# A change to a kernel

A Trainium2 kernel in raw Bass. Each change is traced through the code before it is run; then its result is given, and at the end why.

## The inputs

From the reference program:

~~~python
D_MODEL = 1024
BATCH = 1
SEQ = 256
DEPTH = 2
HG_HEADS = 4
HG_DK = 128
HG_DV = 128
HG_F = HG_HEADS * HG_DK
HG_V = HG_HEADS * HG_DV
HG_CHUNK = 64
SB_HEADS = 8
SB_DH = 64
SB_W = SB_HEADS * SB_DH
SB_BLOCK = 128
PEER_HEADS = 8
PEER_NKEYS = 128
PEER_N = PEER_NKEYS * PEER_NKEYS
PEER_DKEY = 128
PEER_TOPK = 16
PEER_TOK_BLOCK = 16
DN_ALPHA = (2.0 * DEPTH) ** 0.25
DN_BETA = (8.0 * DEPTH) ** -0.25
LN_EPS = 1e-5
RMS_EPS = 1e-6
IN_SIZES = (HG_F, HG_F, HG_V, HG_V, SB_W, SB_W, SB_W, D_MODEL, D_MODEL)
IN_WIDTH = sum(IN_SIZES)
IN_SPLITS = tuple(int(s) for s in np.cumsum(IN_SIZES)[:-1])
GRID_W = 64
CTX_LEN = 256
N_MIXERS = 2
N_HEADS = 16
N_KV_HEADS = 4
HEAD_DIM = D_MODEL // N_HEADS
GROUP = N_HEADS // N_KV_HEADS
Q_DIM = N_HEADS * HEAD_DIM
KV_DIM = N_KV_HEADS * HEAD_DIM
WINDOW = 128
BLOCK = 128
ROPE_THETA = 10000.0
ROPE_QUARTER = HEAD_DIM // 4
CONV_WIDTH = 3
D_FF = 2816
N_MOD = 9
NEG_INF = -1e30
HALF_STEP = 0.5
_drawn_inputs = setup_inputs
def setup_inputs(seed=0):
    out = dict(first_inputs(seed))
    for name, value in second_inputs(seed + 1).items():
        if name != "x":
            out[name + "_2"] = value
    return out
def setup_inputs(seed=0):
    import zlib
    import numpy as np
    out = dict(_drawn_inputs(seed))
    spreads = {}
    factors = {'b_ada': 4.563, 'lb_logits': 8.0, 'hg_norm_g': 32.316, 'attn_sink_2': 8.0}
    for name, (base, spread) in spreads.items():
        noise = np.random.default_rng([zlib.crc32(name.encode()), seed]).standard_normal(out[name].shape)
        drawn = base * np.exp(spread * noise) if base else spread * noise
        out[name] = jnp.asarray(drawn.astype(out[name].dtype))
    for name, factor in factors.items():
        out[name] = (out[name] * factor).astype(out[name].dtype)
    return out
~~~

## The kernel

This version passes the check below. Parts that the changes do not touch are left out, as marked.

~~~python
import math
from contextlib import ExitStack
import numpy as np
import concourse.bass as bass
from concourse import mybir
F32 = mybir.dt.float32
U32 = mybir.dt.uint32
F32R = mybir.dt.float32r
ALU = mybir.AluOpType
ACT = mybir.ActivationFunctionType
AX_X = mybir.AxisListType.X
P = 128
D = 1024
KC = D // P
SEQ = 256
TT = SEQ // P
DEPTH = 2
DN_ALPHA = (2.0 * DEPTH) ** 0.25
# ... lines 19 to 22 left out
SB_DH = 64
PEER_HEADS = 8
TOPK = 16
# ... lines 26 to 28 left out
D_FF = 2816
FC = D_FF // P
HD = 64
# ... lines 32 to 34 left out
QUARTERS = 4
# ... lines 36 to 45 left out
        self.sem = sem
        self.base = 0
    def at(self, k):
        return self.base + k
# ... lines 50 to 52 left out
    def tick(self, ins):
        ins.then_inc(self.count.sem, 1)
        self.n += 1
        self.count.base = self.n
    def wait(self):
        self.eng.wait_ge(self.count.sem, self.n)
    def link(self, ins):
        self.tick(ins)
        self.wait()
# ... lines 62 to 84 left out
        self.name, self.n, self.each, self.cols, self.last = name, n, chunks, cols, last
        self.source, self.split, self.first, self.index = source, split, first, index
# ... lines 87 to 99 left out
    def add(self, name, n, chunks, cols, source, split=True, last=None):
        assert n >= 2
        first = sum(g.n for g in self.groups)
# ... lines 103 to 107 left out
    def end(self):
        self.now += 1
    def group(self, after=0):
        at = self.now + after
# ... lines 112 to 124 left out
        at = g.starts(t, 2 * half)
# ... lines 126 to 140 left out
        left = n - f - 2
        done = f + 2
# ... lines 143 to 162 left out
    def split_hi(self, act, tile, quarters=range(QUARTERS)):
        if tile is None:
            return
        g, t, parity, turn = tile
# ... lines 167 to 173 left out
    def split_lo(self, dve, tile, quarters=range(QUARTERS)):
        if tile is None:
            return
        g, t, parity, _ = tile
# ... lines 178 to 186 left out
        parity, at = g.place(j, turn)
# ... lines 188 to 203 left out
        first, step = cols.start // 512, cols.step // 512
# ... lines 205 to 212 left out
DOWN_TILES = 6
def down_tiles(w):
    def source(t, c0, c1):
        unit, at = 2 * t + c0 // 4, c0 % 4
# ... lines 217 to 222 left out
def _build(nc, ctx, a, out):
    def sb(name, shape, dt=F32):
        return ctx.enter_context(nc.sbuf_tensor(name, shape, dt))
    def signal(name):
        return Signal(ctx.enter_context(nc.semaphore(name)))
# ... lines 228 to 230 left out
    x_tok = sb("x_tok", [P, TT, D])
    z_tok = sb("z_tok", [P, TT, D])
    y_tok = sb("y_tok", [P, TT, D])
    hT_hi = sb("hT_hi", [P, KC, SEQ], F32R)
    hT_lo = sb("hT_lo", [P, KC, SEQ], F32R)
    hT = (hT_hi, hT_lo)
    ident = sb("ident", [P, P])
    tri = sb("tri", [P, P])
    before = sb("before", [P, P])
# ... lines 240 to 246 left out
    adacol = sb("adacol", [P, DEPTH, 48])
    modcol = sb("modcol", [P, DEPTH, 72, 2])
    scol = sb("scol", [P, KC])
    bcol = sb("bcol", [P, KC])
    lbcol = sb("lbcol", [P, DEPTH, 2, HG_HEADS])
    stat = sb("stat", [P, 64])
    eps = sb("eps", [P, 1])
    ln_eps = sb("ln_eps", [P, 1])
    rows = sb("rows", [P, 3, D])
    context_kT = sb("context_kT", [P, 4, SEQ])
    context_v = sb("context_v", [P, TT, NKV * HD])
    ps = ctx.enter_context(nc.psum_tensor("ps", [P, 4, 1024], F32))
    arena, parts, side = None, None, None
# ... lines 260 to 262 left out
    def begin_parts(name, size, dt=F32R, side_size=0):
# ... lines 264 to 266 left out
        if side_size:
            side = inner.enter_context(nc.sbuf_tensor(f"side_{name}", [P, side_size], F32))
        parts = None
        if size:
            parts = inner.enter_context(nc.sbuf_tensor(f"parts_{name}", [P, size], dt))
    def begin_stretch(name, arena_size, parts_size, side_size=0):
# ... lines 273 to 275 left out
        arena = outer.enter_context(nc.sbuf_tensor(f"arena_{name}", [P, arena_size], F32))
# ... lines 277 to 279 left out
        at, out_ = 0, []
# ... lines 281 to 296 left out
    vec_step = signal("vec_step")
    act_step = signal("act_step")
    loaded = signal("loaded")
# ... lines 300 to 302 left out
    vec_ready = signal("vec_ready")
    act_ready = signal("act_ready")
    cols_ready = signal("cols_ready")
    halves_landed = [ctx.enter_context(nc.semaphore(f"half_landed_{k}")) for k in range(4)]
    GR = 8
    row_landed = [signal(f"rows_landed_{s}") for s in range(GR)]
    row_used = signal("row_used")
    turned = signal("turned")
# ... lines 311 to 329 left out
    expd = signal("exponentials_made")
    normalised = signal("normalised")
# ... lines 332 to 338 stand in the diff
    hidden_made = signal("hidden_made")
    merged = signal("merged")
    merged_rounded = signal("merged_rounded")
    merged_split = signal("merged_split")
    ln_variance = signal("ln_variance_made")
    ln_rooted = signal("ln_rooted")
    x_renewed = signal("x_renewed")
# ... lines 346 to 356 left out
    x_rooted = signal("x_rooted")
    x_normed = signal("x_normed")
    pair_turned = signal("pair_turned")
    pair_modulated = signal("pair_modulated")
    pair_split = signal("pair_split")
    gate_columns_made = signal("gate_columns_made")
    gate_row_made = signal("gate_row_made")
    gate_row_kept = signal("gate_row_kept")
# ... lines 365 to 367 left out
    weights = WeightStream(raw, w_hi, w_lo, halves_landed, hi_made, lo_made, used, whole_used)
# ... lines 369 to 402 left out
        at = MOD_BESIDE * l
# ... lines 404 to 424 left out
    V_BMOD = 0
    V_LB, V_HGG = 0, 8
    V_NG, V_CW = 16, 112
    V_LNG, V_LNB = 80, 72
# ... lines 429 to 461 left out
        def _(pe):
            pe.wait_ge(loaded.sem, loaded.base)
            for g, n in enumerate(group_rows):
                pe.transpose(ps[:, 0, g * P:g * P + n], vrows[0:n, g, :], ident[0:n, 0:n]) \
                    .then_inc(pe_done.sem, 1)
        @block.scalar
        def _(act):
            act.wait_ge(vec_ready.sem, vec_ready.at(1))
            for k, at in enumerate((V_C, V_C2, V_CCTX)):
                ins = act.activation(cond[:, :, k], vcol[:, 0, at:at + 8], ACT.Silu)
            ins.then_inc(act_ready.sem, 1)
# ... lines 473 to 499 left out
        def _(act):
            s = Steps(act, act_step)
            s.link(act.activation(lbcol[:, 1, 0, :], lbcol[:, 1, 0, :], ACT.Sigmoid, scale=-1.0))
        @block.vector
        def _(dve):
            dve.wait_ge(act_step.sem, act_step.base)
            for l in range(DEPTH):
                dve.tensor_scalar(lbcol[:, l, 1, :], lbcol[:, l, 0, :], -1.0, 1.0,
                                  ALU.mult, ALU.add)
# ... lines 509 to 523 left out
    def project_features(pe, t, bank, x_parts, j=None, turn=None, arrive=None):
        g = weights.group()
        last = sum(g.each) - 1
        if j is None:
            j, turn = t % 2, t // 2
        for start, n, parts in weights.sections(pe, t, j, turn):
# ... lines 530 to 539 left out
        for start, n, parts in weights.sections(pe, t, t % 2, t // 2):
# ... lines 541 to 549 left out
        last = sum(g.each) - 1
        for start, n, parts in weights.sections(pe, t, t % 2, t // 2):
# ... lines 552 to 584 left out
        dst, bias = adacol[:, l, :], vcol[:, 0, V_BADA + 48 * l:V_BADA + 48 * (l + 1)]
        row = arena[:, 0:1024].rearrange("k (u n) -> k u n", u=2)
        weights.begin(f"ada{l}")
        ahead = weights.first_tile(weights.group(1))
        with nc.Block(no_gpsimd_drain=True) as block:
            @block.sync
            def _(sp):
                weights.feed(sp)
# ... lines 593 to 633 left out
    def modulated_features(src, scale, shift, full, gain=None):
        normed = y_tok
# ... lines 636 to 694 left out
    def context_norm(scale, shift, gain, full, experts, heads):
        normed = y_tok
        with nc.Block(no_gpsimd_drain=True) as block:
# ... lines 698 to 725 left out
            def _(dve):
# ... lines 727 to 731 left out
                dve.reciprocal(stat[:, 4:6], stat[:, 2:4]).then_inc(vec_ready.sem, 1)
# ... lines 733 to 739 left out
    def broadcast_row(pe, column, unit):
        for c in range(KC):
            mm = pe.matmul(ps[:, unit, c * P:(c + 1) * P], column(c).to_broadcast([P, P]), ident[:],
                           start=True, stop=True)
        return mm
    def input_projection(l, qa, sg, km, ia, ga, qb, kb, vb, B, cleared):
# ... lines 746 to 749 left out
        with nc.Block(no_gpsimd_drain=True) as block:
            @block.sync
            def _(sp):
                weights.feed(sp)
# ... lines 754 to 762 left out
            def _(act):
                for t in range(n):
                    split_ahead(act=act, tile=(t, t % 2, t // 2))
                    if t == 1:
                        product_wait(act, t)
                        act.activation(sg.rearrange("p h t -> p (h t)"), ps[:, t % 2, :], ACT.Sigmoid)
                        act.activation(km.rearrange("p h t -> p (h t)"), ps[:, t % 2, :],
                                       ACT.Sigmoid, scale=-1.0).then_inc(unit_free[t % 2].sem, 1)
# ... lines 771 to 780 left out
            def _(dve):
                def scale_gates():
# ... lines 783 to 785 left out
                                          ALU.mult)
                    for h in range(HG_HEADS):
# ... lines 788 to 793 stand in the diff
                    split_ahead(dve=dve, tile=(t, t % 2, t // 2))
                    if t == 1:
# ... lines 796 to 824 left out
            def _(sp):
                weights.feed(sp)
            @block.tensor
            def _(pe):
                for t in range(4):
                    unit_wait(pe, t % 2, t // 2)
                    project_features(pe, t, blocks_of(t % 2), hT)
# ... lines 832 to 839 left out
            def _(dve):
                for t in range(4):
                    split_ahead(dve=dve, tile=(t, t % 2, t // 2))
# ... lines 843 to 912 left out
        def end(self):
            for signal_ in (sb_scored, sb_logged, sb_lost, sb_summed, sb_left, sb_weighed, sb_valued,
                            sb_kept):
                signal_.base += self.GROUPS
# ... lines 917 to 920 left out
        ahead = weights.first_tile(weights.group(1))
        with nc.Block(no_gpsimd_drain=True) as block:
            @block.sync
            def _(sp):
                beside.feed(sp)
# ... lines 926 to 1118 left out
        def _(sp):
            load_rows(sp, l, 0)
            weights.feed(sp)
# ... lines 1122 to 1178 left out
        gain, offset = ln_cols(V_LNG, 1, l, 0), ln_cols(V_LNB, 2, l, 0)
        normed = y_tok
        @block.sync
        def _(sp):
            weights.feed(sp)
# ... lines 1184 to 1282 left out
    def ln_cols(at, group, l, k):
        first = at + (2 * l + k) * KC
        return vcol[:, group, first:first + KC]
# ... lines 1286 to 1405 left out
        def end_phase(self):
            self.first += self.tiles
            for signal_ in (mod_rows, mod_turned, mod_copied):
                signal_.base += self.tiles
            if self.first == weights.group().n:
                weights.end()
# ... lines 1412 to 1443 left out
    def peer_select(l, sc, best, bestf, cand, pos, p12, eq, sel, index, gate):
# ... lines 1445 to 1461 left out
        pairs = weights.group().n // 2
        tiles, mod_tensor, mod_scalar = modulation_programs(
            l, rows[:, 0, :].rearrange("k (u n) -> k u n", u=2))
        with nc.Block(no_gpsimd_drain=True) as block:
            @block.sync
            def _(sp):
                weights.feed(sp)
            @block.tensor
            def _(pe):
                mod_tensor(pe)
            @block.scalar
            def _(act):
                for t in range(TT):
                    mod_scalar(act, t * (pairs // 2), pairs if t else pairs // 2)
                    act.wait_ge(vec_ready.sem, vec_ready.at(t + 1))
                    act.activation(gate[:, t], gate[:, t], ACT.Exp).then_inc(act_ready.sem, 1)
            @block.vector
            def _(dve):
                v = Steps(dve, vec_step)
                for t in range(TT):
# ... lines 1482 to 1500 left out
                    v.wait()
# ... lines 1502 to 1528 left out
                    dve.tensor_tensor(top, top, m, ALU.subtract).then_inc(vec_ready.sem, 1)
# ... lines 1530 to 1536 left out
                dst, bias = modcol[:, l, 72 - 4 * tiles:], vcol[:, 1 + l, V_BMOD + 72 - 4 * tiles:V_BMOD + 72]
# ... lines 1538 to 1543 left out
        mod_turned.base += tiles
        weights.end()
    HEADS = 2 * TT * PEER_HEADS
# ... lines 1547 to 1557 stand in the diff
            self.helped = HEADS // 2 if l else HEADS - 5
# ... lines 1559 to 1567 stand in the diff
            end = HEADS * TOPK
            upto = min(end, (self.done + heads) * TOPK + GR)
            at = self.fetched
            half_way = end // 2
            for slot in range(at, upto):
                left = slot - GR
                if left < 0:
                    gp.wait_ge(row_used.sem, row_used.at(slot + 1))
                elif self.by_tensor(left):
                    gp.wait_ge(row_summed.sem, row_summed.at(self.tensor_before(left) + 1))
                else:
                    gp.wait_ge(row_used.sem, row_used.at(GR + self.vector_before(left) + 1))
                k = slot % half_way
                gp.indirect_dma_start(
                    self.grow[:, slot % GR, :], None, self.tables[slot // half_way],
                    bass.IndirectOffsetOnAxis(ap=self.index[:, k:k + 1], axis=0)) \
                  .then_inc(row_landed[slot % GR].sem, 16)
            self.fetched = upto
        def enter_tile(self, dve, q):
            up, t = q // (HEADS // 2), q // PEER_HEADS % TT
            dve.wait_ge(row_used.sem, row_used.at(GR + self.vector_before(q * TOPK)))
# ... lines 1589 to 1612 stand in the diff
                        + row_landed[k % GR].at(16 * (q * TOPK // GR + k // GR + 1)))
        def use(self, dve, head, first, last, turn=0):
            q = self.done + head
            up = q // (HEADS // 2)
            each = TOPK - SHARED if q >= self.helped else TOPK
# ... lines 1618 to 1622 left out
            if first == 0 and up:
                dve.wait_ge(row_used.sem, turn * each + row_used.at(GR + self.vector_before(q * TOPK)))
                dve.tensor_copy(self.cell, self.acts[:, at]).then_inc(dots_kept.sem, 1)
                dve.wait_ge(dots_kept.sem, turn + dots_kept.at(q + 2))
            for k in range(first, last):
                slot = q * TOPK + k
# ... lines 1629 to 1632 left out
                if up:
                    dve.wait_ge(row_used.sem,
                                turn * each + row_used.at(GR + self.vector_before(slot)))
                    dve.scalar_tensor_tensor(out=self.tile, in0=row, scalar=cell,
                                             in1=self.tile, op0=ALU.mult, op1=ALU.add) \
                       .then_inc(row_used.sem, 1)
                else:
                    dve.tensor_tensor_reduce(row, row, self.tile, 1.0, 0.0,
                                             ALU.mult, ALU.add, cell).then_inc(row_used.sem, 1)
            if last == TOPK and not up:
                dve.wait_ge(row_used.sem, turn * TOPK + row_used.at(GR + (q + 1) * TOPK))
                dve.tensor_copy(self.acts[:, at], self.cell).then_inc(dots_kept.sem, 1)
        def end_phase(self, heads):
            self.done += heads
        def shared_cells(self, act, q, turn):
            at = bass.ds(turn * TOPK + q % (HEADS // 2) * TOPK, TOPK)
            before = self.tensor_before(q * TOPK)
            if before or not isinstance(turn, int):
                act.wait_ge(row_summed.sem, turn * SHARED + row_summed.at(before))
# ... lines 1652 to 1665 stand in the diff
                    cols = slice(half * 512, (half + 1) * 512)
                    mm = pe.matmul(ps[:, t, cols], self.diagonals[:, r, :],
                                   self.grow[:, k % GR, cols], start=opens and r == 0, stop=True,
                                   skip_group_check=True)
                mm.then_inc(row_summed.sem, 1)
        def alone(self, heads):
            pieces = []
            head = 0
            while head < heads:
# ... lines 1675 to 1681 stand in the diff
                def _(dve):
                    for head, n in pieces:
                        if (self.done + head) % PEER_HEADS == 0:
# ... lines 1685 to 1707 stand in the diff
            with nc.Block(no_gpsimd_drain=True) as block:
                @block.scalar
                def _(act):
                    act.activation(self.acts, self.acts, ACT.Gelu).then_inc(act_ready.sem, 1)
                @block.vector
                def _(dve):
                    v = Steps(dve, vec_step)
                    dve.wait_ge(act_ready.sem, act_ready.at(1))
                    v.link(dve.tensor_tensor(self.acts, self.acts,
                                             self.gate.rearrange("p t h k -> p (t h k)"), ALU.mult))
            act_ready.base += 1
        def end(self):
            assert self.done == HEADS
            row_used.base += self.vector_before(HEADS * TOPK)
            row_summed.base += self.tensor_before(HEADS * TOPK)
# ... lines 1723 to 1729 stand in the diff
        if experts is not None:
# ... lines 1731 to 1765 stand in the diff
            @block.sync
            def _(sp):
                weights.feed(sp)
            fetching(block, experts, heads)
            @block.tensor
            def _(pe):
                def tile(t, j, turn):
                    unit_wait(pe, j, turn)
                    project_features(pe, t, blocks_of(j), h, j, turn)
                in_pairs(11, pe, tile)
# ... lines 1776 to 1798 left out
    def token_gate_up(block, name, hff, silu, prod, entry):
        weights.begin(f"gu_{name}")
        @block.sync
        def _(sp):
            weights.feed(sp)
# ... lines 1804 to 1843 left out
    def gate_columns(dve, gate, gain, weight):
        dve.scalar_tensor_tensor(out=bcol[:], in0=gate, scalar=weight, in1=gain,
                                 op0=ALU.mult, op1=ALU.mult).then_inc(gate_columns_made.sem, 1)
# ... lines 1847 to 1855 left out
        normed = y_tok
# ... lines 1857 to 1941 left out
    def load_root_table(act):
        act.activation(stat[:, 60:61], eps[:], ACT.Sqrt)
# ... lines 1944 to 1962 left out
        cols = slice(g * width, (g + 1) * width)
# ... lines 1964 to 1984 left out
        parts = [h.rearrange("p (c t) -> p c t", t=SEQ) for h in hff]
        with nc.Block(no_gpsimd_drain=True) as block:
            @block.sync
            def _(sp):
                weights.feed(sp)
# ... lines 1990 to 2005 left out
            def _(dve):
                gate_columns(dve, *row)
                for t in range(DOWN_TILES):
                    if t // 2 < heads:
                        experts.use(dve, t // 2, 8 * (t % 2), 8 * (t % 2) + 8)
# ... lines 2011 to 2019 left out
        parts = [h.rearrange("p (c t) -> p c t", t=SEQ) for h in hff]
        last = DOWN_TILES - 1
        made = hidden_made.base - 11
        @block.sync
        def _(sp):
            weights.feed(sp)
        @block.tensor
        def _(pe):
            for t in range(DOWN_TILES):
                if t < 3:
                    pe.wait_ge(hidden_made.sem, made + min(11, 4 * t + 4))
                project_down(pe, t, parts, 2)
# ... lines 2032 to 2059 left out
            def _(sp):
                weights.feed(sp)
            fetching(block, experts, heads)
            @block.tensor
            def _(pe):
                gate_row(pe)
                for t in range(2):
                    unit_wait(pe, t, 0)
                    project_tokens(pe, t, tiles_of(t), h)
            @block.scalar
            def _(act):
                for t in range(2):
                    split_ahead(act=act, tile=(t, t, 0))
                    copy_tile(act, t)
                    squares(act, t, 512)
            @block.vector
            def _(dve):
                gate_columns(dve, *row)
                for t in range(2):
                    split_ahead(dve=dve, tile=(t, t, 0))
                    experts.use(dve, 0, 8 * t, 8 * t + 8)
# ... lines 2081 to 2085 left out
    def token_out(block, name, h, ready=None):
        weights.begin(name)
        @block.sync
        def _(sp):
            weights.feed(sp)
        @block.tensor
        def _(pe):
            for t in range(2):
                project_tokens(pe, t, tiles_of(2 + t), h, arrive=None if t else ready)
        @block.scalar
        def _(act):
            load_root_table(act)
            for t in range(2):
                split_ahead(act=act, tile=(t, t, 0), quarters=range(HI_EARLY if t else QUARTERS))
                product_wait(act, t)
                keep_squares(act, 2 + t, t, 512)
        @block.vector
        def _(dve):
            for t in range(2):
                split_ahead(dve=dve, tile=(t, t, 0), quarters=range(LO_EARLY if t else QUARTERS))
                product_wait(dve, t)
                keep_gated(dve, 2 + t, t, 512)
# ... lines 2108 to 2110 left out
    def context_add(parts_y, experts, heads):
        with nc.Block(no_gpsimd_drain=True) as block:
            fetching(block, experts, heads)
            @block.scalar
            def _(act):
                act.wait_ge(vec_ready.sem, vec_ready.at(1))
                act.activation(stat[:, 2:4], stat[:, 0:2], ACT.Sqrt, bias=eps[:], scale=1.0 / D) \
                   .then_inc(act_ready.sem, 1)
            @block.vector
            def _(dve):
                v = Steps(dve, vec_step)
                sums = stat[:, 32:40].rearrange("p (t g) -> p t g", g=4)[:, :, 0:parts_y]
                dve.tensor_reduce(stat[:, 0:2], sums, AX_X, ALU.add).then_inc(vec_ready.sem, 1)
# ... lines 2124 to 2138 left out
            def _(act):
                root_of_sums(act)
            @block.vector
            def _(dve):
                sum_squares(dve, parts_y)
                add_scaled(dve, Steps(dve, vec_step))
# ... lines 2145 to 2152 left out
    def mod_cols(l, k, s):
        return modcol[:, l, k * KC:(k + 1) * KC, s]
    def gain_cols(l, k):
        at = V_NG + (l * 6 + k) * KC
        return vcol[:, 3, at:at + KC]
# ... lines 2158 to 2160 left out
    def enter(parts_y, l, k, gain, weight):
        (full,) = carve((KC, SEQ))
        return token_norm(parts_y, mod_cols(l, k + 1, 0), lambda c: modcol[:, l, k * KC + c, 0:1],
                          gain_cols(l, gain), full,
                          (mod_cols(l, k + 2, 0), gain_cols(l, gain + 1), weight))
    def ffn(name, parts_y, l, k, gain):
        begin_stretch(f"ffn_{name}", 2048, 2 * D_FF * TT)
# ... lines 2168 to 2174 stand in the diff
        h, hff = carve((KC, SEQ), (D_FF * TT,), of=parts)
        silu = rows[:, 0, :].rearrange("p (u n) -> p u n", u=2)
        context_norm_in(l, k, gain, h, experts, heads[0])
        gate_up(name, (h,), (hff,), silu, experts, heads[1])
        down(name, (hff,), experts, heads[2], (mod_cols(l, k + 2, 1), gain_cols(l, gain + 1), 0.5))
# ... lines 2180 to 2183 left out
        at = V_CW + k * KC + c
# ... lines 2185 to 2189 left out
            def _(sp):
                weights.feed(sp)
            fetching(block, experts, heads)
            @block.tensor
            def _(pe):
                for t in range(6):
                    unit_wait(pe, t % 2, t // 2)
                    project_features(pe, t, blocks_of(t % 2), h)
# ... lines 2198 to 2244 left out
        pieces = (slice(0, 4), slice(4, 6), slice(6, 8))
        FIRST = 4
        @block.sync
        def _(sp):
            weights.feed(sp)
        arrive, row_kept = entry(block)
        @block.tensor
        def _(pe):
            for t in range(6):
                unit_wait(pe, t % 2, t // 2)
                if t == 1:
                    row_kept(pe)
                project_features(pe, t, blocks_of(t % 2), hT, arrive=None if t else arrive)
# ... lines 2258 to 2363 left out
    def rotate(dve, v, t, heads, out_, src, cos, sin, tmp, halves=(0, 1)):
# ... lines 2365 to 2380 left out
            def _(sp):
                weights.feed(sp)
# ... lines 2383 to 2394 left out
            def _(act):
                for t in range(2):
                    split_ahead(act=act, tile=(t, t, 0))
# ... lines 2398 to 2511 left out
    def window_attention(block, qkT, rot, rotate_late, kzT, vx, vz, s, pT, band, sink, less_sink):
        STAGES = NQ
        first_tile = weights.first_tile(weights.group())
        late = ps[:, 3, 512:1024]
# ... lines 2516 to 2613 left out
        def _(dve):
# ... lines 2615 to 2626 left out
            def normalise(k):
# ... lines 2628 to 2635 left out
            def keep_sums(k):
# ... lines 2637 to 2639 left out
                src = ps[:, 3, pair % 2 * 512:(pair % 2 + 1) * 512]
                v.link(dve.tensor_copy(hi, src))
                dve.tensor_tensor(lo, src, hi.bitcast(F32), ALU.subtract) \
                   .then_inc(cols_ready.sem, 1)
# ... lines 2644 to 2668 left out
        def ready(pe, pair):
            pe.wait_ge(cols_ready.sem, features + pair + 1)
        return ready
    ada_modulation(0)
    for l in range(DEPTH):
        begin_stretch(f"layer{l}", 11264, 4096, 1024)
        (qa, sg, km, ia, ga, qb, kb, vb, work) = carve(
# ... lines 2676 to 2683 stand in the diff
        o = y_tok[:, 0, :].rearrange("p (t n) -> p t n", t=TT)
        weights.begin(f"beside{l}")
        at = 4 * ADA_FIRST
# ... lines 2687 to 2694 left out
        Y, L, S = [ap[:, 0:2 * StickBreaking.WIDTH].rearrange("p (n w) -> p n w", n=2)
                   for ap in (sg.rearrange("p h t -> p (h t)"), y_tok[:, 0, :], y_tok[:, 1, :])]
# ... lines 2697 to 2699 left out
        _, gates = carve((4096,), (2 * KC, SEQ))
        gate_projection(l, gates)
        hf_tok, index, gate, small, rest = carve((TT, D), (TT, PEER_HEADS, TOPK),
# ... lines 2703 to 2725 left out
        experts = Experts(l, hf_tok, flat_index, gate, grow, acts, small)
# ... lines 2727 to 2730 left out
        else:
            context_ffn("z10", 1, 0, 0, experts, (1, 5, 3, 1))
            h, kz = carve((KC, SEQ), (TT, 2 * NKV, HD), of=parts)
            context_norm_in(1, 3, 2, h, experts, 1)
# ... lines 2735 to 2744 stand in the diff
    begin_stretch("attention", 14592, 0)
    entry = enter(left, 1, 3, 2, 1.0)
    scores, qk, rot, vx, qkT, cos, sin, tmp, band, sink, less_sink, pT = carve(
# ... lines 2748 to 2819 left out
~~~

## The check

Each version is built for the chip and then run in the instruction-level simulator with its race detector on. The run must end, and the outputs must be finite and agree with the reference within bounds. A version can fail by a data race, a semaphore race, a deadlock, NaN or inf, wrong values, a read of memory that it has not written, or a refusal by the build. The simulator fills memory that was never written with NaN and refuses most reads of bytes that still belong to an earlier tile.

## Change 1, to the kernel above

~~~diff
--- before.py
+++ after.py
@@ -332,7 +332,7 @@
     summed = signal("summed")
     dots_kept = signal("dots_kept")
     cells_kept = signal("cells_kept")
-    sum_kept = signal("sum_kept")
+    gate_used = signal("gate_row_used")
     diagonal_made = signal("diagonal_made")
     row_summed = signal("row_summed_by_tensor")
     tile_in_psum = signal("tile_in_psum")
@@ -788,6 +788,8 @@
                         ins = dve.tensor_scalar(sg[:, h, :], sg[:, h, :], lbcol[:, l, 1, h:h + 1],
                                                 lbcol[:, l, 0, h:h + 1], ALU.mult, ALU.add)
                     ins.then_inc(forget_scaled.sem, 1)
+                if l:
+                    renew(dve, Steps(dve, vec_step), 1)
                 for ap in cleared:
                     dve.memset(ap, 0.0)
                 for t in range(n):
@@ -1547,11 +1549,14 @@
     EXPERT_UNIT = 2
     SHARE = 4
     SHARED = TOPK // SHARE
+    SHARED_AT = 1
     class Experts:
         def __init__(self, l, hf_tok, index, gate, grow, acts, small):
             self.hf_tok, self.index, self.gate, self.grow, self.acts = hf_tok, index, gate, grow, acts
             self.y = hf_tok
             self.tile = ps[:, EXPERT_UNIT, :]
+            self.own_last = l > 0
+            self.last_tile = ps[:, EXPERT_UNIT + 1, :] if self.own_last else self.tile
             self.tables = [a[name].rearrange("l n d -> (l n) d") for name in ("peer_u", "peer_v")]
             self.cell = small[:, 32:48]
             self.done, self.fetched = 0, 0
@@ -1559,9 +1564,9 @@
             self.cells = small[:, 48:64]
             self.diagonals = parts[:, 0:SHARED * P].rearrange("p (r n) -> p r n", r=SHARED)
         def by_tensor(self, slot):
-            return slot // TOPK >= self.helped and slot % SHARE == SHARE - 1
+            return slot // TOPK >= self.helped and slot % SHARE == SHARED_AT
         def tensor_before(self, slot):
-            return max(0, slot - self.helped * TOPK) // SHARE
+            return max(0, slot - self.helped * TOPK + SHARE - 1 - SHARED_AT) // SHARE
         def vector_before(self, slot):
             return slot - self.tensor_before(slot)
         def fetch(self, gp, heads):
@@ -1589,24 +1594,18 @@
             n = q // PEER_HEADS
             if not up:
                 ins = dve.tensor_copy(self.tile, self.hf_tok[:, t, :])
+            elif t and self.own_last:
+                dve.wait_ge(gate_row_kept.sem, gate_row_kept.at(1))
+                self.tile = self.last_tile
+                ins = dve.memset(self.tile, 0.0)
             else:
                 if t:
-                    self.keep_sum(dve, t - 1, q)
+                    dve.tensor_copy(self.y[:, t - 1, :], self.tile).then_inc(tile_in_psum.sem, 1)
                     dve.wait_ge(tile_in_psum.sem, tile_in_psum.at(n + 1))
                     n += 1
                 ins = dve.memset(self.tile, 0.0)
             ins.then_inc(tile_in_psum.sem, 1)
             dve.wait_ge(tile_in_psum.sem, tile_in_psum.at(n + 1))
-        def keep_sum(self, dve, t, q):
-            if q > self.helped:
-                dve.wait_ge(row_summed.sem, row_summed.at(self.tensor_before(q * TOPK)))
-                dve.tensor_copy(self.y[:, t, :], self.tile).then_inc(sum_kept.sem, 1)
-                sum_kept.base += 1
-                dve.wait_ge(sum_kept.sem, sum_kept.at(0))
-                ins = dve.tensor_tensor(self.y[:, t, :], self.y[:, t, :], ps[:, t, :], ALU.add)
-            else:
-                ins = dve.tensor_copy(self.y[:, t, :], self.tile)
-            ins.then_inc(tile_in_psum.sem, 1)
         def landed(self, eng, q, k, turn):
             eng.wait_ge(row_landed[k % GR].sem,
                         turn * (16 * TOPK // GR)
@@ -1652,14 +1651,13 @@
             act.copy(self.cells, self.acts[:, at]).then_inc(cells_kept.sem, 1)
             act.wait_ge(cells_kept.sem, turn + cells_kept.at(q - self.helped + 1))
             for r in range(SHARED):
-                k = r * SHARE + SHARE - 1
+                k = r * SHARE + SHARED_AT
                 act.activation(self.diagonals[:, r, :], ident[:], ACT.Copy,
                                scale=self.cells[:, k:k + 1]).then_inc(diagonal_made.sem, 1)
-        def shared_rows(self, pe, q, turn):
-            opens = isinstance(turn, int)
+        def shared_rows(self, pe, q, turn, opens):
             t, before = q // PEER_HEADS % TT, self.tensor_before(q * TOPK)
             for r in range(SHARED):
-                k = r * SHARE + SHARE - 1
+                k = r * SHARE + SHARED_AT
                 pe.wait_ge(diagonal_made.sem, turn * SHARED + diagonal_made.at(before + r + 1))
                 self.landed(pe, q, k, turn)
                 for half in range(2):
@@ -1675,7 +1673,6 @@
                 n = min(heads - head, PEER_HEADS - (self.done + head) % PEER_HEADS)
                 pieces.append((head, n))
                 head += n
-            helped = self.done >= self.helped
             with nc.Block(no_gpsimd_drain=True) as block:
                 fetching(block, self, heads)
                 @block.vector
@@ -1685,23 +1682,6 @@
                             self.enter_tile(dve, self.done + head)
                         with dve.Fori(0, n) as i:
                             self.use(dve, head, 0, TOPK, i)
-                    if helped:
-                        dve.wait_ge(row_used.sem,
-                                    row_used.at(GR + self.vector_before(HEADS * TOPK)))
-                        self.keep_sum(dve, TT - 1, HEADS)
-                if helped:
-                    @block.scalar
-                    def _(act):
-                        for head, n in pieces:
-                            self.shared_cells(act, self.done + head, 0)
-                            with act.Fori(1, n) as i:
-                                self.shared_cells(act, self.done + head, i)
-                    @block.tensor
-                    def _(pe):
-                        for head, n in pieces:
-                            self.shared_rows(pe, self.done + head, 0)
-                            with pe.Fori(1, n) as i:
-                                self.shared_rows(pe, self.done + head, i)
             self.end_phase(heads)
         def weigh(self):
             assert self.done == HEADS // 2
@@ -1723,7 +1703,7 @@
             diagonal_made.base += self.tensor_before(HEADS * TOPK)
             cells_kept.base += HEADS - self.helped
             dots_kept.base += HEADS
-            tile_in_psum.base += HEADS // PEER_HEADS + TT
+            tile_in_psum.base += HEADS // PEER_HEADS + (0 if self.own_last else 1)
             for s_ in range(GR):
                 row_landed[s_].base += 16 * HEADS * TOPK // GR
     def fetching(block, experts, heads):
@@ -1731,35 +1711,244 @@
             @block.gpsimd
             def _(gp):
                 experts.fetch(gp, heads)
-    def peer_end(l, y):
+    def renew(dve, v, t):
+        v.link(dve.tensor_tensor(x_tok[:, t, :], y_tok[:, t, :], rows[:, 1, :], ALU.mult))
+        v.link(dve.tensor_tensor(x_tok[:, t, :], x_tok[:, t, :], rows[:, 2, :], ALU.add))
+    def close_layer(l, experts):
+        last = l == DEPTH - 1
+        first, heads = experts.done, HEADS - experts.done
+        late = max(first, HEADS - PEER_HEADS)
+        looped = late - first
+        normed = y_tok
+        modulated = parts[:, 2048:4096].rearrange("p (c t) -> p c t", t=SEQ)
         ahead = weights.first_tile(weights.group())
+        pairs = KC // 2
+        later_units = (2 if last else 3, 1)
+        def turned_place(t, c):
+            if t == 0:
+                return ps[:, 0, c * P:(c + 1) * P]
+            at = c // 2 % 2 * 512 + c % 2 * P
+            return ps[:, later_units[c // 4], at:at + P]
+        summed_at, normed_at, turned_at, split_at = (24, 26, 28, 29) if last else (27, 28, 29, 30)
+        if last:
+            scale, shift = mod_cols(0, 1, 0), lambda c: modcol[:, 0, c, 0:1]
+        else:
+            scale, shift = adacol[:, 1, 8:16], lambda c: bcol[:, c:c + 1]
         with nc.Block(no_gpsimd_drain=True) as block:
+            fetching(block, experts, heads)
             @block.sync
             def _(sp):
                 load_rows(sp, l, 1)
             @block.tensor
             def _(pe):
                 broadcast_row(pe, lambda c: adacol[:, l, 40 + c:41 + c], 3).then_inc(pe_done.sem, 1)
+                if looped:
+                    experts.shared_rows(pe, first, 0, True)
+                    with pe.Fori(1, looped) as i:
+                        experts.shared_rows(pe, first, i, False)
+                for q in range(late, HEADS):
+                    experts.shared_rows(pe, q, 0, q == late)
+                    if q == turned_at:
+                        pe.wait_ge(x_normed.sem, x_normed.at(1))
+                        for c in range(KC):
+                            mm = pe.transpose(turned_place(0, c), normed[:, 0, c * P:(c + 1) * P], ident[:])
+                        mm.then_inc(turned.sem, 1)
+                    if last and q == HEADS - 2:
+                        pe.wait_ge(gate_columns_made.sem, gate_columns_made.at(1))
+                        pe.wait_ge(act_ready.sem, act_ready.at(1))
+                        broadcast_row(pe, lambda c: bcol[:, c:c + 1], 0).then_inc(gate_row_made.sem, 1)
+                for pair in range(pairs):
+                    if pair % 2 == 0:
+                        pe.wait_ge(x_normed.sem, x_normed.at(2 + pair // 2))
+                    for c in (2 * pair, 2 * pair + 1):
+                        mm = pe.transpose(turned_place(1, c), normed[:, 1, c * P:(c + 1) * P], ident[:])
+                    mm.then_inc(pair_turned.sem, 1)
             @block.scalar
             def _(act):
+                s_ = Steps(act, act_step)
+                def root_of_variance(t):
+                    act.wait_ge(ln_variance.sem, ln_variance.at(t + 1))
+                    act.activation(stat[:, 4 + t:5 + t], stat[:, 2 * t + 1:2 * t + 2], ACT.Sqrt,
+                                   bias=ln_eps[:]).then_inc(ln_rooted.sem, 1)
+                def root_of_squares(t):
+                    act.wait_ge(x_renewed.sem, x_renewed.at(t + 1))
+                    s_.link(act.activation(modulated[:, :, t * P:(t + 1) * P],
+                                           x_tok[:, t, :].rearrange("p (c n) -> p c n", n=P),
+                                           ACT.Square, accum_out=stat[:, 40 + t:41 + t]))
+                    act.activation(stat[:, 42 + t:43 + t], stat[:, 40 + t:41 + t], ACT.Sqrt,
+                                   bias=eps[:], scale=1.0 / D).then_inc(x_rooted.sem, 1)
+                def modulate(t, c):
+                    return act.activation(modulated[:, c, t * P:(t + 1) * P],
+                                          turned_place(t, c), ACT.Identity, bias=shift(c), scale=scol[:, c:c + 1])
+                load_root_table(act)
                 act.wait_ge(pe_done.sem, pe_done.at(1))
-                act.copy(rows[:, 0, :], ps[:, 3, :]).then_inc(act_ready.sem, 1)
-                act.wait_ge(vec_ready.sem, vec_ready.at(1))
-                act.activation(stat[:, 6:8], stat[:, 4:6], ACT.Sqrt).then_inc(act_ready.sem, 1)
-                weights.split_hi(act, ahead)
+                act.copy(rows[:, 0, :], ps[:, 3, :]).then_inc(gate_row_kept.sem, 1)
+                if looped:
+                    experts.shared_cells(act, first, 0)
+                    with act.Fori(1, looped) as i:
+                        experts.shared_cells(act, first, i)
+                for q in range(late, HEADS):
+                    experts.shared_cells(act, q, 0)
+                    if q == late:
+                        weights.split_hi(act, ahead)
+                    if q == summed_at + 1:
+                        root_of_variance(0)
+                    if last and q == normed_at + 1:
+                        root_of_squares(0)
+                    if q == turned_at + 1:
+                        act.wait_ge(cols_ready.sem, cols_ready.at(1))
+                        act.wait_ge(turned.sem, turned.at(1))
+                        for c in range(KC):
+                            s_.tick(modulate(0, c))
+                        s_.wait()
+                        act.activation(hT_hi[:, :, 0:P], modulated[:, :, 0:P], ACT.Copy) \
+                           .then_inc(act_ready.sem, 1)
+                root_of_variance(1)
+                if last:
+                    act.wait_ge(gate_row_made.sem, gate_row_made.at(1))
+                    act.wait_ge(gate_used.sem, gate_used.at(1))
+                    act.copy(rows[:, 0, :], ps[:, 0, :])
+                    root_of_squares(1)
+                for pair in range(pairs):
+                    act.wait_ge(pair_turned.sem, pair_turned.at(pair + 1))
+                    modulate(1, 2 * pair)
+                    modulate(1, 2 * pair + 1).then_inc(pair_modulated.sem, 1)
             @block.vector
             def _(dve):
                 v = Steps(dve, vec_step)
-                dve.wait_ge(act_ready.sem, act_ready.at(1))
-                dve.wait_ge(loaded.sem, loaded.at(32))
-                pieces = [(t, k * 512, y[:, t, k * 512:(k + 1) * 512])
-                          for k in range(2) for t in range(TT)]
-                residual_norm(dve, 2, v, pieces, rows[:, 0, :], rows[:, 1, :], rows[:, 2, :])
-                weights.split_lo(dve, ahead)
+                def columns_in():
+                    if last:
+                        gate_columns(dve, mod_cols(0, 2, 0), gain_cols(0, 1), 0.5)
+                        dve.scalar_tensor_tensor(out=scol[:], in0=scale, scalar=1.0,
+                                                 in1=gain_cols(0, 0), op0=ALU.add, op1=ALU.mult) \
+                           .then_inc(cols_ready.sem, 1)
+                        return
+                    v.link(dve.scalar_tensor_tensor(out=bcol[:], in0=scale, scalar=1.0,
+                                                    in1=ln_cols(V_LNB, 2, l, 1),
+                                                    op0=ALU.add, op1=ALU.mult))
+                    v.link(dve.tensor_tensor(bcol[:], bcol[:], adacol[:, 1, 0:8], ALU.add))
+                    dve.scalar_tensor_tensor(out=scol[:], in0=scale, scalar=1.0,
+                                             in1=ln_cols(V_LNG, 1, l, 1),
+                                             op0=ALU.add, op1=ALU.mult).then_inc(cols_ready.sem, 1)
+                def scale_and_add(t, src):
+                    v.link(dve.tensor_tensor(y_tok[:, t, :], src, rows[:, 0, :], ALU.mult))
+                    v.link(dve.scalar_tensor_tensor(out=x_tok[:, t, :], in0=x_tok[:, t, :],
+                                                    scalar=DN_ALPHA, in1=y_tok[:, t, :],
+                                                    op0=ALU.mult, op1=ALU.add))
+                def variance(t):
+                    for k in range(2):
+                        at = 16 + 12 * t + 6 * k
+                        v.tick(dve.bn_stats(stat[:, at:at + 6], x_tok[:, t, k * 512:(k + 1) * 512]))
+                    v.wait()
+                    dve.bn_aggr(stat[:, 2 * t:2 * t + 2], stat[:, 16 + 12 * t:28 + 12 * t]) \
+                       .then_inc(ln_variance.sem, 1)
+                def parts_of(t):
+                    n = D // (1 + t)
+                    return [slice(k * n, (k + 1) * n) for k in range(1 + t)]
+                def normalise(t):
+                    dve.wait_ge(ln_rooted.sem, ln_rooted.at(t + 1))
+                    v.link(dve.reciprocal(stat[:, 8 + t:9 + t], stat[:, 4 + t:5 + t]))
+                    for cols in parts_of(0 if last else t):
+                        ins = dve.tensor_scalar(normed[:, t, cols], x_tok[:, t, cols],
+                                                stat[:, 2 * t:2 * t + 1], stat[:, 8 + t:9 + t],
+                                                ALU.subtract, ALU.mult)
+                        if last:
+                            v.link(ins)
+                        else:
+                            ins.then_inc(x_normed.sem, 1)
+                def normalise_again(t):
+                    dve.wait_ge(x_rooted.sem, x_rooted.at(t + 1))
+                    v.link(dve.reciprocal(stat[:, 44 + t:45 + t], stat[:, 42 + t:43 + t]))
+                    for cols in parts_of(t):
+                        dve.tensor_scalar(normed[:, t, cols], x_tok[:, t, cols],
+                                          stat[:, 44 + t:45 + t], None, ALU.mult) \
+                           .then_inc(x_normed.sem, 1)
+                def renew_and_tell(t):
+                    v.link(dve.tensor_tensor(x_tok[:, t, :], normed[:, t, :], rows[:, 1, :], ALU.mult))
+                    dve.tensor_tensor(x_tok[:, t, :], x_tok[:, t, :], rows[:, 2, :], ALU.add) \
+                       .then_inc(x_renewed.sem, 1)
+                columns_in()
+                if looped:
+                    experts.enter_tile(dve, first)
+                    with dve.Fori(0, looped) as i:
+                        experts.use(dve, 0, 0, TOPK, i)
+                for q in range(late, HEADS):
+                    experts.use(dve, q - first, 0, TOPK)
+                    if q == summed_at:
+                        dve.wait_ge(gate_row_kept.sem, gate_row_kept.at(1))
+                        if last:
+                            dve.wait_ge(row_summed.sem,
+                                        row_summed.at(experts.tensor_before(late * TOPK)))
+                            scale_and_add(0, ps[:, 0, :])
+                            v.link(dve.tensor_tensor(y_tok[:, 0, :], ps[:, EXPERT_UNIT, :],
+                                                     rows[:, 0, :], ALU.mult))
+                            v.link(dve.tensor_tensor(x_tok[:, 0, :], x_tok[:, 0, :], y_tok[:, 0, :],
+                                                     ALU.add))
+                        else:
+                            scale_and_add(0, experts.y[:, 0, :])
+                        variance(0)
+                    if q == normed_at:
+                        normalise(0)
+                        if last:
+                            dve.wait_ge(loaded.sem, loaded.at(32))
+                            renew_and_tell(0)
+                        else:
+                            weights.split_lo(dve, ahead, (0,))
+                    if last and q == normed_at + 1:
+                        normalise_again(0)
+                    if q == turned_at:
+                        if last:
+                            weights.split_lo(dve, ahead, (0, 1))
+                        else:
+                            dve.wait_ge(loaded.sem, loaded.at(32))
+                            dve.wait_ge(x_normed.sem, x_normed.at(1))
+                            renew(dve, v, 0)
+                            weights.split_lo(dve, ahead, (1,))
+                    if q == split_at:
+                        dve.wait_ge(act_ready.sem, act_ready.at(1))
+                        dve.tensor_tensor(hT_lo[:, :, 0:P], modulated[:, :, 0:P],
+                                          hT_hi[:, :, 0:P].bitcast(F32), ALU.subtract)
+                        weights.split_lo(dve, ahead, (2,))
+                dve.wait_ge(row_summed.sem, row_summed.at(experts.tensor_before(HEADS * TOPK)))
+                scale_and_add(1, ps[:, 1, :])
+                dve.wait_ge(row_used.sem, row_used.at(GR + experts.vector_before(HEADS * TOPK)))
+                dve.tensor_tensor(y_tok[:, 1, :], experts.last_tile, rows[:, 0, :], ALU.mult) \
+                   .then_inc(gate_used.sem, 1)
+                dve.wait_ge(gate_used.sem, gate_used.at(1))
+                v.link(dve.tensor_tensor(x_tok[:, 1, :], x_tok[:, 1, :], y_tok[:, 1, :], ALU.add))
+                variance(1)
+                normalise(1)
+                if last:
+                    renew_and_tell(1)
+                    normalise_again(1)
+                weights.split_lo(dve, ahead, (3,))
+                for pair in range(pairs):
+                    dve.wait_ge(pair_modulated.sem, pair_modulated.at(pair + 1))
+                    at = slice(2 * pair, 2 * pair + 2)
+                    v.link(dve.tensor_copy(hT_hi[:, at, P:SEQ], modulated[:, at, P:SEQ]))
+                    dve.tensor_tensor(hT_lo[:, at, P:SEQ], modulated[:, at, P:SEQ],
+                                      hT_hi[:, at, P:SEQ].bitcast(F32), ALU.subtract)
+        experts.end_phase(heads)
+        experts.end()
         loaded.base += 32
         pe_done.base += 1
-        act_ready.base += 2
-        vec_ready.base += 1
+        act_ready.base += 1
+        turned.base += 1
+        cols_ready.base += 1
+        gate_row_kept.base += 1
+        gate_used.base += 1
+        ln_variance.base += TT
+        ln_rooted.base += TT
+        x_normed.base += 1 + TT
+        pair_turned.base += pairs
+        pair_modulated.base += pairs
+        if last:
+            gate_columns_made.base += 1
+            gate_row_made.base += 1
+            x_renewed.base += TT
+            x_rooted.base += TT
+    def entered(block):
+        return None, lambda pe: None
     def gate_up(name, h, hff, silu, experts, heads):
         weights.begin(f"gu_{name}")
         with nc.Block(no_gpsimd_drain=True) as block:
@@ -2168,7 +2357,8 @@
         hff = carve((D_FF * TT,), (D_FF * TT,), of=parts)
         silu, prod = carve((2, 512), (2, 512))
         with nc.Block(no_gpsimd_drain=True) as block:
-            token_gate_up(block, name, hff, silu, prod, enter(parts_y, l, k, gain, 0.5))
+            entry = entered if parts_y is None else enter(parts_y, l, k, gain, 0.5)
+            token_gate_up(block, name, hff, silu, prod, entry)
             token_down(block, name, hff)
         return 2
     def context_ffn(name, l, k, gain, experts, heads):
@@ -2676,8 +2866,9 @@
             (4, SEQ), (4, SEQ), (4, SEQ), (TT, 512), (TT, 512), (4, SEQ), (4, SEQ), (TT, 512),
             (3072,))
         oa_hi, oa_lo, ob_hi, ob_lo = carve((4, SEQ), (4, SEQ), (4, SEQ), (4, SEQ), of=parts)
-        modulated_features(x_tok, adacol[:, l, 8:16], lambda c: adacol[:, l, c:c + 1],
-                           arena[:, 0:2048].rearrange("p (c t) -> p c t", t=SEQ))
+        if l == 0:
+            modulated_features(x_tok, adacol[:, l, 8:16], lambda c: adacol[:, l, c:c + 1],
+                               arena[:, 0:2048].rearrange("p (c t) -> p c t", t=SEQ))
         ke, scores, cross = work[:, 0:1024], work[:, 1024:2048], work[:, 2048:2560]
         input_projection(l, qa, sg, km, ia, ga, qb, kb, vb, rows[:, 0, :], (rows[:, 2, :], ke, scores))
         oaT, obT = (oa_hi, oa_lo), (ob_hi, ob_lo)
@@ -2735,10 +2926,8 @@
             context_keys(h, kz, context_v[:], context_kT[:], experts, 1)
             experts.alone(HEADS // 2 - experts.done)
             experts.weigh()
-        experts.alone(HEADS - experts.done)
-        experts.end()
-        peer_end(l, hf_tok)
-    left = ffn("x00", 0, 0, 0, 0)
+        close_layer(l, experts)
+    left = ffn("x00", None, 0, 0, 0)
     left = conv(left)
     left = ffn("x01", left, 0, 6, 4)
     left = ffn("x10", left, 1, 0, 0)
~~~

### Trace

1. Hunks in order.
- `sum_kept` becomes `gate_used`.
- `input_projection`: for `l` = 1, `renew(dve, Steps(...), 1)` precedes the memsets; touches `x_tok[:,1]`, `y_tok[:,1]`, `rows[:,1]`, `rows[:,2]`, `vec_step`.
- `SHARED_AT = 1`; `own_last`, `last_tile` = `ps[:,3]`.
- `by_tensor`, `tensor_before`: TensorE takes slots 1 mod 4.
- `enter_tile`: new branch waiting on `gate_row_kept`; `keep_sum` inlined as a copy, removed.
- `shared_cells`, `shared_rows`: k = 4r+1; `opens` is an argument.
- `alone`: helped programs removed.
- `end`: `tile_in_psum.base` += 4 or 5.
- `peer_end` becomes `close_layer`: all four `ps` units, `parts[:, 2048:4096]`, `stat`, `hT`, `rows`, `scol`, `bcol`, many signals.
- `ffn`, main loop: `entered`; `modulated_features` only for l = 0.

2. Counts. HEADS = 32; `helped` = 27 (l=0), 16 (l=1). `tensor_before` = (s+2)//4 with s = slot − helped·16: s = 0,1,2,5,6,16 give 0,0,1,1,2,4, matching tensor slots 1,5,9,13. For l=1, `first` = 16 (`alone(HEADS // 2 - done)`), late = 24, looped = 8. For l=0 `first` is set in left-out lines; `shared_rows` needs q ≥ 27 and `summed_at` = 27, so 27 is the consistent value, looped = 0. `tile_in_psum`: l=0 tiles n = 0,1,2,3 give 1+1+1+2 = 5; l=1 gives 4. Both match `end`. `x_normed`: one for t=0, two for t=1, 3 = 1+TT; TensorE waits at(1), at(2), at(3).

3. Are the expert tiles of layer 1 cleared? `close_layer` calls `experts.enter_tile(dve, first)` once, at q=16: `memset` of `ps[:,2]`. The loop `for q in range(late, HEADS)` calls only `experts.use`. In `alone` the entry is explicit (`if (self.done + head) % PEER_HEADS == 0`), and the `Fori` there passes the first head of a piece, so an entry inside `use` would repeat every turn unless guarded. `down` and the context projection call `use` with no visible `enter_tile`, so some guard may sit in lines 1618 to 1622, which are left out. The branch `elif t and self.own_last` is reachable only at q=24, l=1, which only `use` could trigger. The printed lines cannot settle this; it stays open.

4. `ps[:,3]`, l=1, if entered: TensorE writes the gate row, ScalarE waits `pe_done.at(1)`, copies, increments `gate_row_kept`; the memset follows `gate_row_kept.at(1)`. Closed. For l=0, the pair transposes for c 0..3 go to unit 3, behind `x_normed.at(2)`, which VectorE raises after its own wait on `gate_row_kept.at(1)` at q=27.

5. Unit 0, l=1: TensorE sums tile 0 there; VectorE reads it after `row_summed.at(tensor_before(24·16))` = 32. Transposes at q=28 wait `x_normed.at(1)`, raised at q=27, after the linked read. `broadcast_row` at q=30 waits `act_ready.at(1)`, raised after `s_.wait()` over the eight modulates. ScalarE's copy into `rows[:,0]` waits `gate_used.at(1)`, the last VectorE read. Ordered throughout.

6. Later transposes: c 0,1 in the unit's first bank, 2,3 in the second; c 4..7 in unit 1. ScalarE reads pair p after `pair_turned.at(p+1)` while TensorE writes another bank. Units 1 and 2 were read by VectorE under links or `row_used` waits before `x_normed.at(2)`. No shared bank.

7. Cycles, l=1. ScalarE after cells(25) needs `ln_variance` from VectorE after use(24); after cells(27) `x_renewed` from after use(26); after cells(29) `turned`, from TensorE after rows(28), needing `x_normed` after use(27). VectorE after use(29) needs `act_ready`, after cells(29), which waits `row_summed` for all of head 28. The ring has 8 slots: use(29)'s slot 13 is TensorE's, but slot 14 reuses slot 6, slot 9 reuses TensorE's slot 1, needing cells(29) only, done before ScalarE stalls. TensorE rows(29) follow the transposes, whose wait is already met. After rows(30) TensorE needs `act_ready`, met. l=0 has the same shape, shifted. No cycle found.

8. Is the write of `modulated` ordered in `root_of_squares`? Its Square is linked; later modulates overwrite after the link. VectorE's read of `modulated[:, :, 0:P]` follows `act_ready.at(1)`; t=1 uses columns 128..255. `diagonals` sits at `parts[:, 0:512]`, disjoint. `modulated` is a slice of `parts`, by default F32R, written by ScalarE as `diagonals` is, and read without a bitcast into the subtraction and the copies. The dtype of `parts` at this point is decided in left-out lines; the Trainium skill does not say whether such a read is refused. If the store rounds, `hT_lo` becomes about zero and precision drops.

9. `renew` in `input_projection`. It reads `y_tok[:,1]` (normalise(1) of layer 0), `rows[:,1]`, `rows[:,2]` (loaded, waited at `loaded.at(32)`). Both instructions are linked, so `memset(rows[:, 2, :])` follows completion. `Steps` continues from the base, as repeated use across blocks requires. `x_tok[:,0]` is renewed at q=29 after `x_normed.at(1)`. The folded modulation: normed·g·(1+scale) + b·(1+scale) + shift equals `scol`, `bcol`.

10. Is `adacol[:, 1, ...]` written before `columns_in` in layer 0's close? Only `ada_modulation(0)` is printed; the `beside{l}` group with `ADA_FIRST` is where layer 1's first columns would arise. The passing code reads them straight after `peer_end(0)` with no call between, in `modulated_features`, so they exist before the close. `modcol[:, 0]` is finished in `peer_select`.

11. Same-engine neighbours on VectorE. `columns_in`, last: `bcol` and `scol` are separate. `variance`: stat 16..39, aggregates 0..3, roots 4,5, reciprocals 8,9, squares 40..45; each guarded by a link or signal. `renew_and_tell(1)` then `normalise_again(1)`: waits `x_rooted.at(2)`, behind `x_renewed`. l=0 `normalise(0)` reads `x_tok[:,0]`, and `renew` writes it after `x_normed.at(1)`. l=0 `scale_and_add(0, experts.y[:,0])` reads a copy awaited through `tile_in_psum`. l=0 q=27: `opens` starts unit 1 once; the sum of 20 rows is read after `row_summed.at(20)`.

12. Removed waits: the final `row_used` wait stands in `close_layer` as `row_used.at(GR + vector_before(512))`, and `sum_kept` goes with `keep_sum`. LN epsilon now enters by `ln_eps`; its writer is left out. `split_hi` at q = late precedes `split_lo` quarters 0,1,2,3, all four covered in both layers. `entered` skips `row_kept`, since `rows[:,0]` is copied in the close.

13. Weighing. No printed line shows a certain fault. The riskiest new access is the transposes into `ps[:,0]` over the TensorE sum, closed by `pe.wait_ge(x_normed.sem, x_normed.at(1))`. Open points: the tile entry at q=24 and the F32R `modulated`, either of which would give wrong values or a refusal. The forecast is a pass, with moderate confidence.

Verdict before the run: it passes the check (chance of passing: 57 in 100).

### Result

The version passed the check. It also gave the right result on a Trainium2 chip.

## Why change 1 passed

A near version failed with a data race:

~~~text
PsumBankConflict: PSUM bank conflict (core 0): Activation READ(ps) and the earlier PE WRITE(ps) both use PSUM bank 6, partitions 0-31, and nothing orders them: the earlier instruction is PE instruction #3280 and engine Activation is only synchronized with PE instructions through #3278.
Prior Instruction I-8795 :  PE Matmult out=[dt.float32@ps_set+3456:[[4096, 128], [1, 128]]] in=[dt.float32@ident_set:[[128, 128], [1, 128]], dt.float32@y_tok_set+1408:[[2048, 128], [1, 128]]] start_tensor_calc=True stop_tensor_calc=True is_transpose=True tile_size=(128, 128) tile_position=(0, 0)  update:S[pair_turned]++1
[cut]
~~~

From that version to this one:

~~~diff
--- before.py
+++ after.py
@@ -1723,6 +1723,11 @@
         modulated = parts[:, 2048:4096].rearrange("p (c t) -> p c t", t=SEQ)
         ahead = weights.first_tile(weights.group())
-        turn_unit = (0, 2 if last else 3)
         pairs = KC // 2
+        later_units = (2 if last else 3, 1)
+        def turned_place(t, c):
+            if t == 0:
+                return ps[:, 0, c * P:(c + 1) * P]
+            at = c // 2 % 2 * 512 + c % 2 * P
+            return ps[:, later_units[c // 4], at:at + P]
         summed_at, normed_at, turned_at, split_at = (24, 26, 28, 29) if last else (27, 28, 29, 30)
         if last:
@@ -1747,6 +1752,5 @@
                         pe.wait_ge(x_normed.sem, x_normed.at(1))
                         for c in range(KC):
-                            mm = pe.transpose(ps[:, turn_unit[0], c * P:(c + 1) * P],
-                                              normed[:, 0, c * P:(c + 1) * P], ident[:])
+                            mm = pe.transpose(turned_place(0, c), normed[:, 0, c * P:(c + 1) * P], ident[:])
                         mm.then_inc(turned.sem, 1)
                     if last and q == HEADS - 2:
@@ -1758,6 +1762,5 @@
                         pe.wait_ge(x_normed.sem, x_normed.at(2 + pair // 2))
                     for c in (2 * pair, 2 * pair + 1):
-                        mm = pe.transpose(ps[:, turn_unit[1], c * P:(c + 1) * P],
-                                          normed[:, 1, c * P:(c + 1) * P], ident[:])
+                        mm = pe.transpose(turned_place(1, c), normed[:, 1, c * P:(c + 1) * P], ident[:])
                     mm.then_inc(pair_turned.sem, 1)
             @block.scalar
@@ -1777,6 +1780,5 @@
                 def modulate(t, c):
                     return act.activation(modulated[:, c, t * P:(t + 1) * P],
-                                          ps[:, turn_unit[t], c * P:(c + 1) * P], ACT.Identity,
-                                          bias=shift(c), scale=scol[:, c:c + 1])
+                                          turned_place(t, c), ACT.Identity, bias=shift(c), scale=scol[:, c:c + 1])
                 load_root_table(act)
                 act.wait_ge(pe_done.sem, pe_done.at(1))
~~~

The tightest place is the t=1 pair loop in `close_layer`, where TensorE transposes pair p+1 without waiting for ScalarE to finish pair p; ScalarE waits only `pair_turned.at(pair + 1)`. The deciding rule comes from the Trainium skill, "PSUM — Partial Sum Buffer": two engines on one bank × quadrant at once collide, even on disjoint columns.

`turned_place` keeps it right. `at = c // 2 % 2 * 512 + c % 2 * P` with `later_units[c // 4]` puts the four pairs in banks 6, 7, 2, 3 for l=0 and 4, 5, 2, 3 for the last layer, so no two pairs share a bank.

The near version wrote `ps[:, turn_unit[1], c * P:(c + 1) * P]`, four chunks of 128 to a bank. The message names the transpose at `ps_set+3456` = 3·1024 + 3·128: unit 3, c=3, bank 6, layer 0, reading `y_tok_set+1408` = 1024 + 384. ScalarE was synchronized only through #3278, two PE instructions before #3280, so its read was likely pair 0's `modulate` in the same bank. Message and skill page agree. The t=0 layout is contiguous in both versions; there `turned.at(1)` follows all eight transposes.

The trace in hindsight. Step 6 decided it: each pair gets its own bank, which the near version's conflict confirms as the real risk; step 13 ranked the `ps[:,0]` transposes above it. Step 6's "Units 1 and 2" covers the last layer; l=0 uses units 3 and 1. Step 7's example holds: slot 9 is itself TensorE's (9 % 4 = 1), but `fetch` refills the ring in slot order, so the later slots that `use(29)` takes wait behind slot 9 for `row_summed` of slot 1. Step 10's "with no call between" is loose: `begin_stretch` and `carve` are called there, though neither `peer_end` nor any printed line between writes `adacol`. Steps 2 (`first` = 27), 3, 8, 10 and 12 rested on left-out lines. The passed check and the correct result on the chip show that the tile entry at q=24, the `modulated` dtype and `ln_eps` do no harm; the lines that decide them stay unprinted.

To carry over. When one engine reads a PSUM piece behind a per-piece semaphore while TensorE goes on writing the next pieces, compute the bank (512 fp32 columns) of every piece and check that no piece still to be written shares a bank with one being read.
